# Decoder block with gated recurrence, retention, cross-attention and gated feed-forward

A Trainium2 kernel in raw Bass, and a series of changes to it. Each change is traced through the code, then its result is given.

The sync engine streams 260 pairs of weight panels into the four slots of `raw`; the scalar engine copies each panel to a rounded part `whi`, the vector engine subtracts to get `wlo`, and the tensor engine multiplies both parts in `narrow` and `wide`. Narrow results collect in PSUM banks 4 and 5, wide results in banks 0 to 3, and `bankA` and `bankB` serve transposes, scores and gates. Numbering the panel pairs as steps w, each vector step w but the last two brings `lo_done` to 2w + 6 in two splits, each tensor step w needs `lo_done` at 2w + 1 and 2w + 2 and brings `panels_used` to 2w + 2, and the scalar and vector `step` functions start on that count. Side work such as norms, the recurrent scan, rotations and softmax is hung before, between or after the two splits of a step. Order between engines comes only from counted semaphores, with `Chain` counting an engine's own dependent instructions.

## The inputs

The reference program's inputs, by name, type and shape:

~~~text
x: float32 [1, 256, 2048]
mem: float32 [1, 256, 2048]
positions: int32 [1, 256]
norm1_g: float32 [1, 2048]
w_in: float32 [1, 2048, 6144]
ret_g: float32 [1, 1024]
rg_conv_w: float32 [1, 4, 1024]
rg_conv_b: float32 [1, 1024]
rg_wa: float32 [1, 8, 128, 128]
rg_ba: float32 [1, 8, 128]
rg_wx: float32 [1, 8, 128, 128]
rg_bx: float32 [1, 8, 128]
rg_lambda: float32 [1, 1024]
w_out: float32 [1, 2048, 2048]
norm2_g: float32 [1, 2048]
norm_mem_g: float32 [1, 2048]
xa_wq: float32 [1, 2048, 2048]
xa_wk: float32 [1, 2048, 2048]
xa_wv: float32 [1, 2048, 2048]
xa_wo: float32 [1, 2048, 2048]
norm3_g: float32 [1, 2048]
ffn_w_up: float32 [1, 2048, 11264]
ffn_conv_w: float32 [1, 3, 11264]
ffn_conv_b: float32 [1, 11264]
ffn_w_down: float32 [1, 5632, 2048]
final_g: float32 [2048]
~~~

## The kernel

This version passes the check below. Parts that the changes do not touch are left out, as marked.

~~~python
from contextlib import ExitStack
import numpy as np
import concourse.bass as bass
from concourse import mybir
F32 = mybir.dt.float32
F32R = mybir.dt.float32r
I32 = mybir.dt.int32
ALU = mybir.AluOpType
ACT = mybir.ActivationFunctionType
AX_X = mybir.AxisListType.X
ds = bass.ds
P = 128
D = 2048
T = 256
TT = T // P
KT = D // P
R = 1024
RH = 4
RD = R // RH
LB = 8
XH = 4
XD = D // XH
FF = 5632
EPS = 1e-6
NF = FF // P
GF = 4
NG = NF // GF
CG = 512
NCG = D // CG
C_VM, C_KM = 0, 16
C_YU = C_KM + KT
C_V = C_YU + 16
C_H = C_V + 8
C_OP = C_H + 6 * RH
C_Q = C_OP + 16
C_XO = C_Q + KT
C_F = C_XO + 16
NC = C_F + 2 * NF + NF
W_KM, W_YU, W_H, W_Q, W_F = 0, 16, 32, 56, 72
PAN = 1024
WIDE_ORDER = ((0, 0), (0, 1), (0, 2), (1, 0), (1, 1), (1, 2), (0, 3), (1, 3))
MEM_PIECES = ((0, 2), (2, 4), (4, 8), (8, 12), (12, 16))
O_GM, O_G1, O_G2, O_G3 = 0, KT, 2 * KT, 3 * KT
O_RETG = 4 * KT
O_CW = O_RETG + R // P
O_CB = O_CW + 4 * LB
O_BA, O_BX, O_LAM = O_CB + LB, O_CB + 2 * LB, O_CB + 3 * LB
O_INV = O_LAM + LB
O_FC = O_INV + 1
NCOL = O_FC + 4 * 2 * NF
class Chain:
    def __init__(self, eng, sem):
        self.eng, self.sem, self.base, self.n, self.reg, self.per = eng, sem, 0, 0, 0, 0
    def value(self):
        return self.reg * self.per + (self.base + self.n)
    def link(self, ins):
        ins.then_inc(self.sem, 1)
        self.n += 1
        self.eng.wait_ge(self.sem, self.value())
    def mark(self, ins):
        ins.then_inc(self.sem, 1)
        self.n += 1
    def wait(self):
        self.eng.wait_ge(self.sem, self.value())
    def enter(self, reg, per, start=0):
        self.base += self.n - start * per
        self.n, self.reg, self.per, self.start = 0, reg, per, start
    def leave(self, end):
        assert self.n == self.per, (self.n, self.per)
        self.base += end * self.per
        self.n, self.reg, self.per = 0, 0, 0
def build(nc, stream, cols, xin, memin, xt_in, memt_in, pos, gates, decay, ident_in, gfin_in, out):
    with ExitStack() as ctx:
        def sb(name, shape, dt=F32):
            return ctx.enter_context(nc.sbuf_tensor(name, shape, dt))
        def sem(name):
            return ctx.enter_context(nc.semaphore(name))
# ... lines 78 to 112 left out
        ps = ctx.enter_context(nc.psum_tensor("ps", [P, 8, 512], F32))
        bankA, bankB = ps[:, 6, :], ps[:, 7, :]
        raw_landed = [sem(f"raw_landed{i}") for i in range(4)]
        hi_done, lo_done, panels_used = sem("hi_done"), sem("lo_done"), sem("panels_used")
        hl_copied = sem("hl_copied")
        par_in, ident_in_s, pos_in, mask_in, fpar_in = (sem(n) for n in ("par_in", "id_in", "pos_in", "mask_in", "fpar_in"))
        mem_in = [sem(f"mem_in{i}") for i in range(len(MEM_PIECES))]
        mem_rows_in, x_rows_in, halves_set = sem("mem_rows_in"), sem("x_rows_in"), sem("halves_set")
        ones_set = sem("ones_set")
        chain_v, chain_a = sem("chain_v"), sem("chain_a")
        mt_hi, mt_lo = sem("mt_hi"), sem("mt_lo")
        ss_done, ms_ready, rt_ready, diag_ready, row_done, row_read = (
            sem(n) for n in ("ss_done", "ms_ready", "rt_ready", "diag_ready", "row_done", "row_read"))
        x_in, xt_hi, xt_lo = sem("x_in"), sem("xt_hi"), sem("xt_lo")
        gw_in, un_ready, uc0_done, uc_ready, yn_ready, gates_done, i_ready = (
            sem(n) for n in ("gw_in", "un_ready", "uc0_done", "uc_ready", "yn_ready", "gates_done", "i_ready"))
        trig_r, trig_s, lam_e0, lam_e1 = sem("trig_r"), sem("trig_s"), sem("lam_e0"), sem("lam_e1")
        lru_s, lru_h, lru_hi, lru_lo = sem("lru_s"), sem("lru_h"), sem("lru_hi"), sem("lru_lo")
        qk_ready, s_done, sm_ready, r_done, ssr_done, msr_ready, rtr_ready, rn_ready = (
            sem(n) for n in ("qk_ready", "s_done", "sm_ready", "r_done", "ssr_done", "msr_ready", "rtr_ready", "rn_ready"))
        t_done, ret_o, ret_hi, ret_lo, g_ready, sg_done = (
            sem(n) for n in ("t_done", "ret_o", "ret_hi", "ret_lo", "g_ready", "sg_done"))
        xres_in, gfin_sem = sem("xres_in"), sem("gfin_in")
        stage_ready, stage_kept, nt_tr, nt_hi, nt_lo = (
            sem(n) for n in ("stage_ready", "stage_kept", "nt_tr", "nt_hi", "nt_lo"))
        qT_ready, sc_done, nb_ready, p_ready, pt_done, pT_ready, pv_done, rden_ready = (
            sem(n) for n in ("qT_ready", "sc_done", "nb_ready", "p_ready", "pt_done", "pT_ready", "pv_done", "rden_ready"))
        on0_ready, on1_ready, ot_done, ot_hi, ot_lo = (
            sem(n) for n in ("on0_ready", "on1_ready", "ot_done", "ot_hi", "ot_lo"))
        up_ready, cv_done, cva_ready, sil_done, hh_ready, hh_hi, hh_lo = (
            sem(n) for n in ("up_ready", "cv_done", "cva_ready", "sil_done", "hh_ready", "hh_hi", "hh_lo"))
        fin_added, fin_rms, out_sem = sem("fin_added"), sem("fin_rms"), sem("out_sem")
        out_ready = [sem("out_ready_dve"), sem("out_ready_act")]
        def f32(ap):
            return ap.bitcast(F32)
        def two(bank):
            return bank.rearrange("p (a b) -> p a b", a=2)
        block = ctx.enter_context(nc.Block())
        @block.sync
        def _(sp):
            for s in range(4):
                sp.dma_start(raw[:, s, :], stream[s]).then_inc(raw_landed[s], 16)
            with sp.Fori(1, NC // 2) as m:
                for s in range(4):
                    sp.wait_ge(lo_done, 4 * m + (s - 3))
                    sp.dma_start(raw[:, s, :], stream[4 * m + s]).then_inc(raw_landed[s], 16)
            for n in range(2):
                for tt in range(TT):
                    sp.wait_ge(out_ready[tt], n + 1)
                    sp.dma_start(out[tt * P:(tt + 1) * P, n * R:(n + 1) * R],
                                 zout[:, tt, n * R:(n + 1) * R]).then_inc(out_sem, 16)
            sp.wait_ge(out_sem, 16 * 2 * TT)
        @block.gpsimd
        def _(pool):
            nc.gpsimd.memset(ones[:], 1.0).then_inc(ones_set, 1)
            pool.wait_ge(lru_lo, LB)
            pool.dma_start(xres[:], xin.rearrange("(t p) d -> p t d", p=P)).then_inc(xres_in, 16)
            pool.dma_start(gfin, gfin_in).then_inc(gfin_sem, 16)
        @block.tensor
        def _(pe):
            def mm(o, l, r, start, stop):
                return nc.tensor.matmul(o, l, r, start=start, stop=stop, skip_group_check=True)
            def narrow(m, pr, lhs, at={}):
                acc = ps[:, 4 + pr, :]
                for s in range(2):
                    pe.wait_ge(lo_done, 4 * m + (2 * pr + s + 1))
                    for k in range(8):
                        kk = 8 * s + k
                        if kk in at:
                            at[kk]()
                        w = slice(k * P, (k + 1) * P)
                        mm(acc, whi[:, 2 * pr + s, w], lhs[:, kk].rearrange("p a b -> p (a b)"), kk == 0, False)
                        last = mm(acc[:, :T], wlo[:, 2 * pr + s, w], lhs[:, kk, 0, :], False, kk == KT - 1)
                    last.then_inc(panels_used, 1)
            def wide(m, pr, lhs, kts, banks, start, stop, mid=None):
                for s in range(2):
                    pe.wait_ge(lo_done, 4 * m + (2 * pr + s + 1))
                    for k in range(2):
                        kt = kts[2 * s + k]
                        w = slice(k * CG, (k + 1) * CG)
                        hi, lo = whi[:, 2 * pr + s, w], wlo[:, 2 * pr + s, w]
                        first, end = start and s + k == 0, stop and s + k == 2
                        for tt in range(TT):
                            x_hi = lhs[:, kt, 0, tt * P:(tt + 1) * P]
                            x_lo = lhs[:, kt, 1, tt * P:(tt + 1) * P]
                            o = ps[:, banks + tt, :]
                            mm(o, x_hi, hi, first, False)
                            mm(o, x_hi, lo, False, False)
                            last = mm(o, x_lo, hi, False, end)
                    last.then_inc(panels_used, 1)
                    if s == 0 and mid:
                        mid()
            def row_of(n):
                pe.wait_ge(diag_ready, n + 1)
                for tt in range(TT):
                    last = mm(bankA[:, tt * P:(tt + 1) * P], ones[:], tmp[:, 6, tt * P:(tt + 1) * P], True, True)
                last.then_inc(row_done, 1)
            def norm_tr(g):
                pe.wait_ge(stage_ready, 2 * g + 2)
                for j in range(4):
                    if j % 2 == 0 and not isinstance(g, int) or g > 0:
                        pe.wait_ge(nt_lo, 4 * g - 2 + j // 2 * 2)
                    bank = bankA if j < 2 else bankB
                    for tt in range(TT):
                        last = nc.tensor.transpose(bank[:, (j % 2) * T + tt * P:(j % 2) * T + (tt + 1) * P],
                                                   stage[:, g % 2, tt, j * P:(j + 1) * P], ident[:])
                    if j % 2:
                        last.then_inc(nt_tr, 1)
            def vm_at(n):
                if n == 5:
                    pe.wait_ge(ones_set, 1)
                    row_of(0)
                elif n == 10:
                    row_of(1)
            for n in range(16):
                g, kp = WIDE_ORDER[n % 8]
                if n in (0, 1, 2, 6):
                    pe.wait_ge(mt_lo, 4 * kp + 4)
                wide(n // 2, n % 2, mixT, range(4 * kp, 4 * kp + 4), 2 * g, kp == 0, kp == 3,
                     (lambda n=n: vm_at(n)) if n in (5, 10) else None)
            with pe.Fori(0, KT // 2) as i:
                for pr in range(2):
                    narrow(C_KM // 2 + i, pr, mixT)
            pe.wait_ge(xt_lo, KT)
            with pe.Fori(0, LB) as n:
                narrow(C_YU // 2 + n, 0, xT)
                narrow(C_YU // 2 + n, 1, xT)
                pe.wait_ge(uc_ready, n + 1)
                pe.wait_ge(gw_in, 16 * n + 16)
                mm(bankA[:, :T], gw[:, :P], scr[:, 3, :], True, True)
                mm(bankA[:, T:], gw[:, P:], scr[:, 3, :], True, True).then_inc(gates_done, 1)
            for n, (g, kp) in enumerate(WIDE_ORDER):
                wide(C_V // 2 + n // 2, n % 2, xT, range(4 * kp, 4 * kp + 4), 2 * g, kp == 0, kp == 3)
            def ret_scores(h):
                pe.wait_ge(qk_ready, 4 * h + 4)
                for e in range(2):
                    mm(bankA[:, :T], scr[:, 2 + e, :P], scr[:, e, :], e == 0, e == 1)
                for e in range(2):
                    last = mm(bankA[:, T:T + P], scr[:, 2 + e, P:], scr[:, e, P:], e == 0, e == 1)
                last.then_inc(s_done, 1)
            def ret_out(h):
                pe.wait_ge(sm_ready, 2 * h + 2)
# ... lines 255 to 281 left out
            for half in range(2):
                for n, (g, kp) in enumerate(WIDE_ORDER):
                    k0 = (8, 12, 0, 4)[kp]
                    if half == 0 and n == 1:
                        ret_tr(RH)
                    if half == 0:
                        if kp < 2:
                            pe.wait_ge(lru_lo, 4 * kp + 4)
                        else:
                            pe.wait_ge(ret_lo, 4 * (kp - 1))
                    mid = (lambda g=2 * half - 1 + n // 7: norm_tr(g)) if n == 7 or (n == 0 and half) else None
                    wide(C_OP // 2 + 4 * half + n // 2, n % 2, mixT, range(k0, k0 + 4), 2 * g, kp == 0, kp == 3, mid)
            NEXT = {4: lambda: norm_tr(3), 8: lambda: pe.wait_ge(nt_lo, 12), 12: lambda: pe.wait_ge(nt_lo, KT)}
            def scores(h1):
                pe.wait_ge(qT_ready, 4 * h1)
                for tt in range(TT):
                    for f in range(4):
                        last = mm(bankA[:, tt * T:(tt + 1) * T], tmp[:, f, tt * P:(tt + 1) * P],
                                  kT[:, (h1 - 1) * 4 + f, :], f == 0, f == 3)
                last.then_inc(sc_done, 1)
            def probs_tr(h1):
                pe.wait_ge(p_ready, 2 * h1)
                for mt in range(2):
                    for tt in range(TT):
                        last = nc.tensor.transpose(bankB[:, mt * T + tt * P:mt * T + (tt + 1) * P],
                                                   scr[:, tt, mt * P:(mt + 1) * P], ident[:])
                last.then_inc(pt_done, 1)
            def attend(h1):
# ... lines 310 to 325 left out
            ATT = (scores, probs_tr, attend, attend_tr)
            pe.wait_ge(nt_lo, 8)
            for j in range(4):
                narrow(C_Q // 2 + j // 2, j % 2, xT, {} if j else NEXT)
# ... lines 330 to 332 left out
            for half in range(2):
                for n, (g, kp) in enumerate(WIDE_ORDER):
                    if half == 0:
                        pe.wait_ge(ot_lo, 2 * kp + 2)
                    mid = None
                    if half == 0 and n < 4:
                        mid = lambda f=ATT[n]: f(XH)
                    elif n == 7 or (n == 0 and half):
                        mid = lambda g=4 + 2 * half - 1 + n // 7: norm_tr(g)
                    wide(C_XO // 2 + 4 * half + n // 2, n % 2, mixT, range(4 * kp, 4 * kp + 4), 2 * g, kp == 0, kp == 3, mid)
            def up(m, n=2 * GF, at={}):
                for j in range(n):
                    narrow(m + j // 2, j % 2, xT, {} if j else at)
            def down(m, g, k0=0):
                pe.wait_ge(hh_lo, GF * g)
                for n in range(NCG):
                    wide(m + n // 2, n % 2, mixT, range(k0, k0 + GF), 2 * (n % 2), True, True)
            pe.wait_ge(nt_lo, KT + 8)
            NEXT = {4: lambda: norm_tr(7), 8: lambda: pe.wait_ge(nt_lo, KT + 12), 12: lambda: pe.wait_ge(nt_lo, 2 * KT)}
            narrow(C_F // 2, 0, xT, NEXT)
            narrow(C_F // 2, 1, xT, {4: lambda: row_of(2)})
            up(C_F // 2 + 1, 2 * GF - 2)
            with pe.Fori(1, NG - 1) as g:
                m = C_F // 2 - 2 + 6 * g
                up(m, 2)
                down(m + 1, g)
                up(m + 3, 6)
            up(NC // 2 - 8)
            down(NC // 2 - 4, NG - 1)
            down(NC // 2 - 2, NG, GF)
        @block.scalar
        def _(act):
            ch = Chain(act, chain_a)
            A = nc.scalar.activation
            def split(m, pr, s):
                act.wait_ge(raw_landed[2 * pr + s], 16 * m + 32)
                act.wait_ge(panels_used, 4 * m + (2 * pr + s + 1))
                A(whi[:, 2 * pr + s, :], raw[:, 2 * pr + s, :], ACT.Copy).then_inc(hi_done, 1)
            def step(m, pr, do0=None, do1=None, do2=None, splits=True):
                act.wait_ge(panels_used, 4 * m + (2 * pr + 2))
                if do0:
                    do0()
                if splits:
                    split(m, pr, 0)
                if do1:
                    do1()
                if splits:
                    split(m, pr, 1)
                if do2:
                    do2()
            def copy_hl(pr):
                A(hl[:, pr, :], ps[:, 4 + pr, T:], ACT.Copy).then_inc(hl_copied, 1)
            def sqrt_ms(n):
                act.wait_ge(ms_ready, n + 1)
                A(sm_[:, 1, :], sm_[:, 0, :], ACT.Sqrt).then_inc(rt_ready, 1)
            def hi_tiles(src, dst, gain, f0, s):
                for j in range(2):
                    A(dst[:, f0 + j, 0, :], src[:, j, :], ACT.Copy,
                      scale=par[:, ds(f0 + (gain + j), 1)]).then_inc(s, 1)
            act.dma_start(par[:, :O_FC], cols[:, :O_FC]).then_inc(par_in, 16)
            for r, (k0, k1) in enumerate(MEM_PIECES):
                act.dma_start(kT[:, k0:k1, :], memt_in[:, k0:k1, :]).then_inc(mem_in[r], 16)
            act.dma_start(ident[:], ident_in).then_inc(ident_in_s, 16)
            act.dma_start(scr[:, 2, :].bitcast(I32), pos).then_inc(pos_in, 16)
            for tt in range(TT):
                act.dma_start(mem_rows[tt], memin[tt * P:(tt + 1) * P, :]).then_inc(mem_rows_in, 16)
            act.wait_ge(par_in, 16)
            def mem_hi(r):
                act.wait_ge(mem_in[r], 16)
                for f in range(*MEM_PIECES[r]):
                    A(mixT[:, f, 0, :], kT[:, f, :], ACT.Copy, scale=par[:, O_GM + f:O_GM + f + 1]).then_inc(mt_hi, 1)
            def first(s):
                act.wait_ge(raw_landed[s], 16)
                A(whi[:, s, :], raw[:, s, :], ACT.Copy).then_inc(hi_done, 1)
            mem_hi(0)
            first(0)
# ... lines 409 to 413 left out
            def row_squares(rows, junk_of):
                for tt in range(TT):
                    ch.link(A(junk_of[tt], rows[tt], ACT.Square, accum_out=ssum[:, tt, 0:1]))
                A(sm_[:, 2, :], ssum[:, :, 0], ACT.Copy).then_inc(ss_done, 1)
            def mem_squares():
                act.wait_ge(mem_rows_in, 32)
                row_squares(mem_rows, mem_rows)
            def load_x_rows():
                act.dma_start(xres[:], xin.rearrange("(t p) d -> p t d", p=P)).then_inc(x_rows_in, 16)
                act.dma_start(par[:, O_FC:], cols[:, O_FC:]).then_inc(fpar_in, 16)
                sqrt_ms(0)
            def x_squares():
                act.wait_ge(x_rows_in, 16)
                row_squares([xres[:, tt, :] for tt in range(TT)], [xres[:, tt, :] for tt in range(TT)])
            def lam_exp():
                act.wait_ge(lam_e0, 1)
                A(lg[:, 1, :], lg[:, 0, :], ACT.Exp, scale=-1.0).then_inc(lam_e1, 1)
            def sines():
                act.wait_ge(trig_r, 1)
                A(tmp[:, 4, :], tmp[:, 3, :], ACT.Sin).then_inc(trig_s, 1)
                A(tmp[:, 5, :], tmp[:, 3, :], ACT.Sin, scale=0.5).then_inc(trig_s, 1)
# ... lines 435 to 438 left out
            with act.Fori(0, KT // 2) as i:
                def load_x():
                    act.wait_ge(lo_done, 4 * i + (2 * C_KM + 4))
                    act.dma_start(xstage, xt_in[:, ds(2 * i, 2), :]).then_inc(x_in, 16)
                    copy_hl(0)
                def x_hi():
                    act.wait_ge(x_in, 16 * i + 16)
                    hi_tiles(xstage, xT, O_G1, 2 * i, xt_hi)
# ... lines 447 to 450 left out
            with act.Fori(0, LB) as n:
                ch.reg = n
                def u0():
                    act.dma_start(gw, gates[n]).then_inc(gw_in, 16)
                    copy_hl(0)
                def u1():
                    act.wait_ge(un_ready, n + 1)
                    A(scr[:, 3, :], scr[:, 2, :], ACT.Identity, scale=par[:, ds(4 * n + (O_CW + 3), 1)],
                      bias=par[:, ds(n + O_CB, 1)]).then_inc(uc0_done, 1)
                def y1():
                    act.wait_ge(gates_done, n + 1)
                    ch.link(A(scr[:, 4, :], bankA[:, :T], ACT.Tanh, scale=0.5, bias=half[:, ds(n, 1)]))
                    A(scr[:, 5, :], bankA[:, T:], ACT.Tanh, scale=0.5, bias=half[:, ds(n + LB, 1)]).then_inc(i_ready, 1)
                    ch.mark(A(lru_t[:, n, :], scr[:, 4, :], ACT.Tanh, scale=cs[:, ds(n, 1)], bias=cs[:, ds(n, 1)]))
                def y2():
                    act.wait_ge(yn_ready, n + 1)
                    A(gel[:, n, :], scr[:, 6, :], ACT.Gelu_apprx_tanh)
                step(C_YU // 2 + n, 0, u0, u1)
                step(C_YU // 2 + n, 1, lambda: copy_hl(1), y1, y2)
            ch.leave(LB)
            act.dma_start(dmask[:], decay).then_inc(mask_in, 16)
            def lru_root(n):
                if not isinstance(n, int) or n > 0:
                    act.wait_ge(lru_h, n)
                A(tmp[:, 4, :], lru_t[:, n, :], ACT.Sqrt, scale=-1.0).then_inc(lru_s, 1)
            def lru_part(n):
                act.wait_ge(lru_h, n + 1)
                A(mixT[:, LB + n, 0, :], tmp[:, 5, :], ACT.Copy).then_inc(lru_hi, 1)
            ch.wait()
            for n in range(8):
# ... lines 481 to 484 left out
            def silus(h1):
                act.wait_ge(g_ready, 2 * h1)
                for e in range(2):
                    A(scrg[:, 2 + e, :], scrg[:, e, :], ACT.Tanh, scale=0.5).then_inc(sg_done, 1)
            def ret_parts(h1):
                act.wait_ge(ret_o, 2 * h1)
                for e in range(2):
                    A(mixT[:, 2 * (h1 - 1) + e, 0, :], scr[:, 6 + e, :], ACT.Copy).then_inc(ret_hi, 1)
# ... lines 493 to 499 left out
            def ret_root(h):
                act.wait_ge(msr_ready, h + 1)
                A(sm_[:, 6, :], sm_[:, 5, :], ACT.Sqrt).then_inc(rtr_ready, 1)
# ... lines 503 to 521 left out
            def norm_hi(g, gain):
                for b in range(2):
                    act.wait_ge(nt_tr, 2 * g + b + 1)
                    hi_tiles(two((bankA, bankB)[b]), xT, gain, (4 * g + 2 * b) % KT, nt_hi)
# ... lines 526 to 538 left out
            def exps(h):
                act.wait_ge(nb_ready, h + 1)
                for tt in range(TT):
                    A(scr[:, tt, :], bankA[:, tt * T:(tt + 1) * T], ACT.Exp, scale=sm_[:, 4, tt:tt + 1],
                      bias=sm_[:, 6, tt:tt + 1], accum_out=sm_[:, 7, tt:tt + 1]).then_inc(p_ready, 1)
            def scale_out(h1):
                act.wait_ge(pv_done, h1)
                act.wait_ge(rden_ready, h1)
                A(scr[:, 6:8, :].rearrange("p a b -> p (a b)"), bankB, ACT.Copy, scale=sm_[:, 3, 1:2]).then_inc(on1_ready, 1)
            def out_parts(h1):
                act.wait_ge(ot_done, h1)
                for b in range(2):
                    A(mixT[:, ds(4 * h1 + (2 * b - 4), 2), 0, :], two((bankA, bankB)[b]), ACT.Copy).then_inc(ot_hi, 1)
            def q_head(h, tail):
                m = C_Q // 2 + 2 * h
# ... lines 554 to 562 left out
            def last_tap(u, ab):
                act.wait_ge(up_ready, u + 1)
                A(tmp[:, 2 + ab, :], tmp[:, ab, :], ACT.Identity, scale=par[:, ds(4 * u + (O_FC + 2), 1)],
                  bias=par[:, ds(4 * u + (O_FC + 3), 1)]).then_inc(cv_done, 1)
            def silu(q):
                act.wait_ge(cva_ready, q + 1)
                A(tmp[:, 4, :], tmp[:, 2, :], ACT.Silu).then_inc(sil_done, 1)
            def hidden_hi(q, k, k0=0):
                act.wait_ge(hh_ready, q + 1)
                A(mixT[:, k0 + k, 0, :], hold[:, k % 2, :], ACT.Copy).then_inc(hh_hi, 1)
            hold = scr[:, 0:2, :]
            def pair(m, g, k, hi_now, k0=0):
                u, q = 8 * g + 2 * k, 4 * g + k
                step(m, 0, lambda: copy_hl(0), lambda: last_tap(u, 0), lambda: silu(q))
                step(m, 1, lambda: copy_hl(1), lambda: last_tap(u + 1, 1),
                     (lambda: hidden_hi(q, k, k0)) if hi_now else None)
# ... lines 579 to 592 left out
            def squares(n):
                for tt in range(TT):
                    act.wait_ge(fin_added, 2 * NCG * (NG - 1) + 2 * n + tt + 1)
                    if n + tt:
                        act.wait_ge(ss_done, 2 + 2 * n + tt)
# ... lines 598 to 603 left out
            sqrt_ms(4)
            act.wait_ge(fin_rms, 1)
            for n in range(2):
                A(zout[:, 1, n * R:(n + 1) * R], zout[:, 1, n * R:(n + 1) * R], ACT.Copy,
                  scale=rcol[:, 4, 1:2]).then_inc(out_ready[1], 1)
        @block.vector
        def _(dve):
            V = nc.vector
            ch = Chain(dve, chain_v)
            def split(m, pr, s):
                dve.wait_ge(hi_done, 4 * m + (2 * pr + s + 5))
                V.tensor_tensor(wlo[:, 2 * pr + s, :], raw[:, 2 * pr + s, :], f32(whi[:, 2 * pr + s, :]),
                                ALU.subtract).then_inc(lo_done, 1)
            def step(m, pr, do0=None, do1=None, do2=None, splits=True):
                dve.wait_ge(panels_used, 4 * m + (2 * pr + 2))
                if do0:
                    do0()
                if splits:
                    split(m, pr, 0)
                if do1:
                    do1()
                if splits:
                    split(m, pr, 1)
                if do2:
                    do2()
            def narrow_sum(w, pr, dst):
                dve.wait_ge(hl_copied, w + 1)
                return V.tensor_tensor(dst, ps[:, 4 + pr, :T], hl[:, pr, :], ALU.add)
            def lo_tiles(src, dst, gain, f0, s):
                for j in range(2):
                    V.scalar_tensor_tensor(out=dst[:, f0 + j, 1, :], in0=src[:, j, :],
                                           scalar=par[:, ds(f0 + (gain + j), 1)], in1=f32(dst[:, f0 + j, 0, :]),
                                           op0=ALU.mult, op1=ALU.subtract).then_inc(s, 1)
            def mean_of(src):
                V.tensor_scalar(sm_[:, 0, :], src, 1.0 / D, EPS, ALU.mult, ALU.add).then_inc(ms_ready, 1)
            def inv_root(n):
                dve.wait_ge(rt_ready, n + 1)
                ch.link(V.reciprocal(rcol[:, n, :], sm_[:, 1, :]))
            def diag_of(n, k):
                for tt in range(TT):
                    last = V.tensor_scalar(tmp[:, 6, tt * P:(tt + 1) * P], ident[:], rcol[:, n, tt:tt + 1], None, ALU.mult)
                last.then_inc(diag_ready, 1)
            def read_row(k, dst=row[:]):
                dve.wait_ge(row_done, k + 1)
                V.tensor_copy(dst, bankA[:, :T]).then_inc(row_read, 1)
                dve.wait_ge(row_read, k + 1)
            dve.wait_ge(par_in, 16)
            def mem_lo(r):
                for f in range(*MEM_PIECES[r]):
                    dve.wait_ge(mt_hi, f + 1)
                    V.scalar_tensor_tensor(out=mixT[:, f, 1, :], in0=kT[:, f, :], scalar=par[:, O_GM + f:O_GM + f + 1],
                                           in1=f32(mixT[:, f, 0, :]), op0=ALU.mult, op1=ALU.subtract).then_inc(mt_lo, 1)
            def first(s):
                dve.wait_ge(hi_done, s + 1)
                V.tensor_tensor(wlo[:, s, :], raw[:, s, :], f32(whi[:, s, :]), ALU.subtract).then_inc(lo_done, 1)
            mem_lo(0)
            first(0)
            mem_lo(1)
# ... lines 662 to 664 left out
            first(3)
            def rms(n):
                dve.wait_ge(ss_done, n + 1)
                mean_of(sm_[:, 2, :])
                inv_root(n)
                dve.wait_ge(ident_in_s, 16)
                if n:
                    dve.wait_ge(row_read, n)
                diag_of(n, n)
            def abs_lambda():
                lam = par[:, O_LAM:O_LAM + LB]
                ch.link(V.tensor_scalar(lg[:, 2, :], lam, -1.0, None, ALU.mult))
                V.tensor_tensor(lg[:, 0, :], lam, lg[:, 2, :], ALU.max).then_inc(lam_e0, 1)
# ... lines 678 to 695 left out
            def angles():
                dve.wait_ge(pos_in, 16)
                ch.link(V.tensor_copy(tmp[:, 0, :], scr[:, 2, :].bitcast(I32)))
                ch.link(V.tensor_scalar(tmp[:, 0, :], tmp[:, 0, :], par[:, O_INV:O_INV + 1], None, ALU.mult))
# ... lines 700 to 705 left out
            def cosines():
                dve.wait_ge(trig_s, 2)
                ch.link(V.tensor_tensor(tmp[:, 5, :], tmp[:, 5, :], tmp[:, 5, :], ALU.mult))
                ch.link(V.tensor_scalar(tmp[:, 5, :], tmp[:, 5, :], -2.0, 1.0, ALU.mult, ALU.add))
            def cos_sin():
                V.tensor_tensor(csr[:, 0, :], tmp[:, 5, :], row[:], ALU.mult)
                ch.link(V.tensor_tensor(csr[:, 1, :], tmp[:, 4, :], row[:], ALU.mult))
            TWO_PI = two_pi_parts()
            ROUND = 1.5 * 2.0 ** 23
            PI_IN = float(np.nextafter(np.float32(np.pi), np.float32(0)))
            def vm_out(g):
                for tt in range(TT):
                    V.tensor_scalar(vm[:, tt, g * CG:(g + 1) * CG], ps[:, 2 * (g % 2) + tt, :], rcol[:, 0, tt:tt + 1],
                                    None, ALU.mult)
            side = {0: lambda: mem_lo(3), 1: lambda: mem_lo(4), 3: lambda: rms(0), 5: lambda: read_row(0, row_mem),
                    8: lambda: rms(1), 9: abs_lambda, 10: lambda: read_row(1), 11: log_sigmoid, 12: angles, 13: cosines}
            for n in range(16):
                g = {6: 0, 7: 1, 14: 2, 15: 3}.get(n)
                step(n // 2, n % 2, None if g is None else lambda: vm_out(g), side.get(n))
            ch.enter(0, 2)
            with dve.Fori(0, KT // 2) as i:
                ch.reg = i
                def key(pr):
                    ch.link(narrow_sum(W_KM + 2 * i + pr, pr, tmp[:, pr, :]))
                    V.tensor_tensor(kT[:, 2 * i + pr, :], tmp[:, pr, :], row_mem, ALU.mult)
                def x_lo():
                    dve.wait_ge(xt_hi, 2 * i + 2)
                    lo_tiles(xstage, xT, O_G1, 2 * i, xt_lo)
                step(C_KM // 2 + i, 0, lambda: key(0))
                step(C_KM // 2 + i, 1, lambda: key(1), x_lo)
            ch.leave(KT // 2)
            dve.wait_ge(lo_done, 2 * (C_YU + 2))
            cos_sin()
            ch.enter(0, 4)
            with dve.Fori(0, LB) as n:
                ch.reg = n
                def u0():
                    ch.link(narrow_sum(W_YU + 2 * n, 0, tmp[:, 0, :]))
                    V.tensor_tensor(scr[:, 2, :], tmp[:, 0, :], row[:], ALU.mult).then_inc(un_ready, 1)
                def u1():
                    dve.wait_ge(uc0_done, n + 1)
                    for tap in (2, 1, 0):
                        sh = 3 - tap
# ... lines 749 to 751 left out
                        if tap:
                            ch.link(ins)
                    ins.then_inc(uc_ready, 1)
                def y0():
                    ch.link(narrow_sum(W_YU + 2 * n + 1, 1, tmp[:, 1, :]))
                    V.tensor_tensor(scr[:, 6, :], tmp[:, 1, :], row[:], ALU.mult).then_inc(yn_ready, 1)
                def y1():
                    dve.wait_ge(i_ready, n + 1)
                    dve.wait_ge(uc_ready, n + 1)
                    V.scalar_tensor_tensor(out=lru_gx[:, n, :], in0=scr[:, 5, :], scalar=1.0, in1=scr[:, 3, :],
                                           op0=ALU.add, op1=ALU.mult)
# ... lines 763 to 773 left out
            def lru_coef(n):
                ch.link(V.tensor_scalar(tmp[:, 2, :], lru_t[:, n, :], -1.0, 1.0, ALU.mult, ALU.add))
                ch.link(V.reciprocal(tmp[:, 3, :], tmp[:, 2, :]))
                ch.link(V.tensor_scalar(tmp[:, 2, :], tmp[:, 3, :], 2.0, -1.0, ALU.mult, ALU.add))
            def lru_scan(n):
# ... lines 779 to 781 left out
                ch.link(V.tensor_tensor_scan(lru_t[:, n, :], tmp[:, 2, :], tmp[:, 3, :], 0.0, ALU.mult, ALU.add))
                V.tensor_tensor(tmp[:, 5, :], lru_t[:, n, :], gel[:, n, :], ALU.mult).then_inc(lru_h, 1)
            def lru_split(n):
                dve.wait_ge(lru_hi, n + 1)
                V.tensor_tensor(mixT[:, LB + n, 1, :], tmp[:, 5, :], f32(mixT[:, LB + n, 0, :]), ALU.subtract).then_inc(lru_lo, 1)
            def v_out(g):
                for tt in range(TT):
                    V.tensor_scalar(vbuf[:, tt, g * CG:(g + 1) * CG], ps[:, 2 * g + tt, :], rcol[:, 1, tt:tt + 1],
                                    None, ALU.mult)
            for n in range(8):
                do0 = (lambda: v_out(n - 6)) if n >= 6 else None
                if n % 2:
                    step(C_V // 2 + n // 2, 1, do0, lambda: lru_scan(n // 2), lambda: lru_split(n // 2))
                else:
                    step(C_V // 2 + n // 2, 0, do0, lambda: lru_coef(n // 2))
            def mask_scores(h):
                dve.wait_ge(s_done, h + 1)
                s0 = scr[:, 4:6, :].rearrange("p a b -> p (a b)")
                V.tensor_tensor(s0[:, :T], bankA[:, :T], dmask[:, h, :], ALU.mult).then_inc(sm_ready, 1)
                V.tensor_tensor(s0[:, T:T + P], bankA[:, T:T + P], dmask[:, h, :P], ALU.mult).then_inc(sm_ready, 1)
            def ret_mean(h):
                dve.wait_ge(ssr_done, 2 * h + 2)
# ... lines 804 to 820 left out
            def ret_split(h1):
                for e in range(2):
                    dve.wait_ge(ret_hi, 2 * h1 - 1 + e)
                    V.tensor_tensor(mixT[:, 2 * (h1 - 1) + e, 1, :], scr[:, 6 + e, :],
                                    f32(mixT[:, 2 * (h1 - 1) + e, 0, :]), ALU.subtract).then_inc(ret_lo, 1)
            def gate_in(h, e, w, pr):
                ch.link(narrow_sum(w, pr, tmp[:, e, :]))
                V.tensor_tensor(scrg[:, e, :], tmp[:, e, :], row[:], ALU.mult).then_inc(g_ready, 1)
            def head(h, tail):
                m, w, n = C_H // 2 + 3 * h, W_H + 6 * h, LB // 2 + h
                def q1(w, d):
                    ch.link(narrow_sum(w, 1, tmp[:, 1, :]))
                    rotate(d)
# ... lines 834 to 853 left out
            def norm_lo(g, gain):
                for b in range(2):
                    dve.wait_ge(nt_hi, 4 * g + 2 * b + 2)
                    lo_tiles(two((bankA, bankB)[b]), xT, gain, (4 * g + 2 * b) % KT, nt_lo)
# ... lines 858 to 867 left out
            def wait_xres():
                dve.wait_ge(xres_in, 16)
            def rms_of_stage(n):
                dve.wait_ge(stage_kept, 16 * (n - 1))
                ch.link(V.tensor_reduce(sm_[:, 3, :], ssum[:, :, 0:4], AX_X, ALU.add))
                mean_of(sm_[:, 3, :])
                inv_root(n)
            wide_norm(C_OP, 0, O_G2, {(0, 0): lambda: ret_gate(RH), (0, 5): wait_xres}, {(0, 0): lambda: ret_split(RH)})
            def q_scale():
                rms_of_stage(2)
                V.tensor_scalar(sm_[:, 4, :], rcol[:, 2, :], XD ** -0.5, None, ALU.mult)
                ch.link(V.tensor_scalar(sm_[:, 5, :], rcol[:, 2, :], -XD ** -0.5, None, ALU.mult))
            def softmax_max(h):
                dve.wait_ge(sc_done, h + 1)
                ch.link(V.tensor_reduce(sm_[:, 2, :], two(bankA), AX_X, ALU.max))
                V.tensor_tensor(sm_[:, 6, :], sm_[:, 2, :], sm_[:, 5, :], ALU.mult).then_inc(nb_ready, 1)
            def copy_probs(h1):
                dve.wait_ge(pt_done, h1)
                V.tensor_copy(scr[:, 2:4, :].rearrange("p a b -> p (a b)"), bankB).then_inc(pT_ready, 1)
                dve.wait_ge(p_ready, 2 * h1)
                V.reciprocal(sm_[:, 3, :], sm_[:, 7, :]).then_inc(rden_ready, 1)
# ... lines 889 to 901 left out
                def q(j):
                    narrow_sum(w + j, j % 2, tmp[:, j, :]).then_inc(qT_ready, 1)
# ... lines 904 to 917 left out
            def up(u, ab, w):
                ch.link(narrow_sum(w, ab, tmp[:, 5, :]))
                V.tensor_tensor(tmp[:, ab, :], tmp[:, 5, :], row[:], ALU.mult).then_inc(up_ready, 1)
            def taps(u, ab):
                dve.wait_ge(cv_done, u + 1)
# ... lines 923 to 931 left out
            def hidden(q, k):
                dve.wait_ge(sil_done, q + 1)
                V.tensor_tensor(hold[:, k % 2, :], tmp[:, 4, :], tmp[:, 3, :], ALU.mult).then_inc(hh_ready, 1)
            def hidden_lo(q, k, k0=0):
                dve.wait_ge(hh_hi, q + 1)
                V.tensor_tensor(mixT[:, k0 + k, 1, :], hold[:, k % 2, :], f32(mixT[:, k0 + k, 0, :]),
                                ALU.subtract).then_inc(hh_lo, 1)
            hold = scr[:, 0:2, :]
            def pair(m, g, k, lo_now, first=None, k0=0):
                u, q, w = 8 * g + 2 * k, 4 * g + k, W_F + 8 * g + 2 * k
                def up_a():
                    if first:
                        first()
                    up(u, 0, w)
                def b1():
                    taps(u + 1, 1)
                    hidden(q, k)
                step(m, 0, up_a, lambda: taps(u, 0))
                step(m, 1, lambda: up(u + 1, 1, w + 1), b1, (lambda: hidden_lo(q, k, k0)) if lo_now else None)
            def add_down(n):
                for tt in range(TT):
                    x = xres[:, tt, n * CG:(n + 1) * CG]
                    V.tensor_tensor(x, ps[:, 2 * (n % 2) + tt, :], x, ALU.add).then_inc(fin_added, 1)
            def read_row2():
                read_row(2)
# ... lines 957 to 973 left out
            def times_gain(n):
                dve.wait_ge(fin_added, 2 * NCG * (NG - 1) + 2 * n + 2)
                for tt in range(TT):
                    cg = slice(n * CG, (n + 1) * CG)
                    ins = V.tensor_tensor(zout[:, tt, cg], xres[:, tt, cg], gfin[:, cg], ALU.mult)
                ch.mark(ins)
            for n in range(NCG):
                step(NC // 2 - 2 + n // 2, n % 2, lambda: add_down(n), lambda: times_gain(n), splits=n < 2)
            dve.wait_ge(ss_done, 2 + 2 * NCG)
            ch.link(V.tensor_reduce(sm_[:, 3, :], ssum[:, :, 0:4], AX_X, ALU.add))
            mean_of(sm_[:, 3, :])
            dve.wait_ge(rt_ready, 5)
            V.reciprocal(rcol[:, 4, :], sm_[:, 1, :]).then_inc(fin_rms, 1)
            dve.wait_ge(fin_rms, 1)
            for n in range(2):
                V.tensor_scalar(zout[:, 0, n * R:(n + 1) * R], zout[:, 0, n * R:(n + 1) * R], rcol[:, 4, 0:1], None,
                                ALU.mult).then_inc(out_ready[0], 1)
def two_pi_parts():
    rest, parts = 2 * np.pi, []
# ... lines 993 to 1005 left out
def narrow_chunks(w):
    k, n = w.shape
    return w.reshape(k // P, P, n // P, P).transpose(2, 1, 0, 3).reshape(n // P, P, k)
def wide_chunks(w):
    k, n = w.shape
    return w.reshape(k // 512, 4, P, n // CG, CG).transpose(0, 3, 2, 1, 4).reshape(k // 512, n // CG, P, 4 * CG)
def wide_stream(w, parts=(0, 1, 2, 3)):
    c = wide_chunks(w)
    return np.stack([c[parts[kp], 2 * i + g] for i in range(c.shape[1] // 2) for g, kp in WIDE_ORDER])
def transposed(x):
    return np.ascontiguousarray(x.reshape(T, KT, P).transpose(2, 1, 0))
# ... lines 1017 to 1034 left out
    def tiles(v):
        return v.reshape(-1, P).T
# ... lines 1037 to 1042 left out
def kernel(**inputs):
# ... lines 1044 to 1060 left out
    args = {n: nc.dram_tensor("in_" + n, v.shape, mybir.dt.from_np(v.dtype), kind="ExternalInput").ap()
            for n, v in arrays.items()}
    out = nc.dram_tensor("out_x", (T, D), F32, kind="ExternalOutput").ap()
# ... lines 1064 to 1067 left out
~~~

## The check

Each version is built for the chip and then run in the instruction-level simulator with its race detector on. The run must end, and the outputs must be finite and agree with the reference within bounds. A version can fail by a data race (a PSUM bank conflict among them), a semaphore race, a deadlock, NaN or inf, wrong values, a read of memory that it has not written, or a refusal by the build. The simulator fills memory that was never written with NaN and refuses most reads of bytes that still belong to an earlier tile.

## Change 1, to the kernel above

~~~diff
--- before.py
+++ after.py
@@ -165,6 +165,8 @@
         @block.gpsimd
         def _(pool):
             nc.gpsimd.memset(ones[:], 1.0).then_inc(ones_set, 1)
+            pool.dma_start(ident[:], ident_in).then_inc(ident_in_s, 16)
+            pool.dma_start(scr[:, 2, :].bitcast(I32), pos).then_inc(pos_in, 16)
             pool.wait_ge(lru_lo, LB)
             pool.dma_start(xres[:], xin.rearrange("(t p) d -> p t d", p=P)).then_inc(xres_in, 16)
             pool.dma_start(gfin, gfin_in).then_inc(gfin_sem, 16)
@@ -219,17 +221,17 @@
                     if j % 2:
                         last.then_inc(nt_tr, 1)
             def vm_at(n):
-                if n == 5:
+                if n == 6:
                     pe.wait_ge(ones_set, 1)
                     row_of(0)
-                elif n == 10:
+                elif n == 12:
                     row_of(1)
             for n in range(16):
                 g, kp = WIDE_ORDER[n % 8]
                 if n in (0, 1, 2, 6):
                     pe.wait_ge(mt_lo, 4 * kp + 4)
                 wide(n // 2, n % 2, mixT, range(4 * kp, 4 * kp + 4), 2 * g, kp == 0, kp == 3,
-                     (lambda n=n: vm_at(n)) if n in (5, 10) else None)
+                     (lambda n=n: vm_at(n)) if n in (6, 12) else None)
             with pe.Fori(0, KT // 2) as i:
                 for pr in range(2):
                     narrow(C_KM // 2 + i, pr, mixT)
~~~

The gpsimd queue gains loads of `ident` and of `pos` into `scr[:, 2, :]`, and the tensor engine's `row_of(0)` and `row_of(1)` move from steps 5 and 10 to 6 and 12. Two things are to be checked: whether `ident_in_s` and `pos_in` at 16 still mean that all writes to their buffers have landed, and whether `row_of` is reachable while `read_row` waits on `row_done`.

`pool.dma_start(ident[:], ident_in).then_inc(ident_in_s, 16)` follows one memset and no wait. The scalar queue still holds `act.dma_start(ident[:], ident_in).then_inc(ident_in_s, 16)`, behind its loads of `par` and five `kT` pieces, also without a wait. Both transfers write all of `ident`, so `ident_in_s` climbs to 32 while `rms` waits for 16. The Trainium skill's DMA page says that only a waited completion semaphore orders transfers, and that two in flight on one semaphore fill its count together. Sixteen can then be part of each, with rows of `ident` still being written when `diag_of` reads. `pos_in` and `scr[:, 2, :]` hold the same fault, met second because the scalar queue issues `pos` after `ident`.

Vector step 5 brings `lo_done` to 15 before `read_row(0, row_mem)` waits, and the first half of `wide` at step 6 needs 13. Step 10 brings it to 25, and step 12 needs 25. Both `row_of` calls are reached, so the two unordered writes of `ident` are what breaks this version.

Verdict: it fails with a data race.

Result: the version failed with a data race.

~~~text
RaceCondition: Single-core race (core 0)
WRITE(ident) without proper synchronization with prior op WRITE(ident) that updates id_in to 16, but this WRITE only waited on id_in >= 0. Both are SDMA packets (numbered per (queue, engine) ring, over the whole run, in the order their producers registered them): prior is packets on SWDGE queue 0 (qPoolDynamic) engines 0,1,2,3,4,5,6,7,8,9,10,11,12,13,14,15 (#0 on engine 0); current is packets on HWDGE queue of Activation (qActDynamicHW) engines 0,1,2,3,4,5,6,7,8,9,10,11,12,13,14,15 (#6 on engine 0): different DMA queues, and nothing but a waited semaphore orders packets across queues. Remedy:  [cut]
[cut]
~~~

## Change 2, to the kernel above

~~~diff
--- before.py
+++ after.py
@@ -141,7 +141,7 @@
             sem(n) for n in ("on0_ready", "on1_ready", "ot_done", "ot_hi", "ot_lo"))
         up_ready, cv_done, cva_ready, sil_done, hh_ready, hh_hi, hh_lo = (
             sem(n) for n in ("up_ready", "cv_done", "cva_ready", "sil_done", "hh_ready", "hh_hi", "hh_lo"))
-        fin_added, fin_rms, out_sem = sem("fin_added"), sem("fin_rms"), sem("out_sem")
+        fin_prod, fin_added, fin_rms, out_sem = sem("fin_prod"), sem("fin_added"), sem("fin_rms"), sem("out_sem")
         out_ready = [sem("out_ready_dve"), sem("out_ready_act")]
         def f32(ap):
             return ap.bitcast(F32)
@@ -150,15 +150,19 @@
         block = ctx.enter_context(nc.Block())
         @block.sync
         def _(sp):
-            for s in range(4):
-                sp.dma_start(raw[:, s, :], stream[s]).then_inc(raw_landed[s], 16)
+            for kind, i in (("mem", 0), ("w", 0), ("mem", 1), ("w", 1), ("w", 2), ("mem", 2), ("w", 3), ("mem", 3), ("mem", 4)):
+                if kind == "w":
+                    sp.dma_start(raw[:, i, :], stream[i]).then_inc(raw_landed[i], 16)
+                else:
+                    k0, k1 = MEM_PIECES[i]
+                    sp.dma_start(kT[:, k0:k1, :], memt_in[:, k0:k1, :]).then_inc(mem_in[i], 16)
             with sp.Fori(1, NC // 2) as m:
                 for s in range(4):
                     sp.wait_ge(lo_done, 4 * m + (s - 3))
                     sp.dma_start(raw[:, s, :], stream[4 * m + s]).then_inc(raw_landed[s], 16)
-            for n in range(2):
-                for tt in range(TT):
-                    sp.wait_ge(out_ready[tt], n + 1)
+            for tt in range(TT):
+                for n in range(2):
+                    sp.wait_ge(out_ready[n], tt + 1)
                     sp.dma_start(out[tt * P:(tt + 1) * P, n * R:(n + 1) * R],
                                  zout[:, tt, n * R:(n + 1) * R]).then_inc(out_sem, 16)
             sp.wait_ge(out_sem, 16 * 2 * TT)
~~~

The sync queue now interleaves loads of `kT` pieces with the first weight loads, the output loop is reordered with a new `out_ready` index, and a semaphore `fin_prod` is declared. Two things are to be checked: whether `mem_in[r]` at 16 guarantees that all writes to that piece of `kT` have landed, and whether each `out_ready[n]` wait covers the slice of `zout` then sent.

The new list starts with `("mem", 0)`, so the sync queue issues `kT[:, 0:2, :]` first, with an increment on `mem_in[0]` and no wait. The scalar queue's loop `for r, (k0, k1) in enumerate(MEM_PIECES):` still issues the same five pieces after `par`, also with no wait. Each byte of `kT` thus has two writers on two queues, each `mem_in[r]` climbs to 32, and `mem_hi(r)` waits for 16. The Trainium skill's DMA page leaves transfers unordered until a full completion count has been waited for, so neither write follows the other, and the 16 can be made of increments from both.

In the output loop `tt` = 0, `n` = 1 waits for `out_ready[1]` at 1, the scalar engine's scaling of `zout[:, 1, :R]`, then sends `zout[:, 0, R:2 * R]`, whose vector write is the second increment of `out_ready[0]`. That slice is uncovered: a second fault, at the kernel's end. `kT` is written at its start, so its race is met first.

Verdict: it fails with a data race.

Result: the version failed with a data race.

~~~text
RaceCondition: Single-core race (core 0)
WRITE(kT) without proper synchronization with prior op WRITE(kT) that updates mem_in0 to 16, but this WRITE only waited on mem_in0 >= 0. Both are SDMA packets (numbered per (queue, engine) ring, over the whole run, in the order their producers registered them): prior is packets on HWDGE queue of SP (qSPDynamicHW) engines 0,1,2,3,4,5,6,7,8,9,10,11,12,13,14,15 (#0 on engine 0); current is packets on HWDGE queue of Activation (qActDynamicHW) engines 0,1,2,3,4,5,6,7,8,9,10,11,12,13,14,15 (#1 on engine 0): different DMA queues, and nothing but a waited semaphore orders packets across queues. Remedy [cut]
[cut]
~~~

## Change 3, to the kernel above

~~~diff
--- before.py
+++ after.py
@@ -124,8 +124,8 @@
         ss_done, ms_ready, rt_ready, diag_ready, row_done, row_read = (
             sem(n) for n in ("ss_done", "ms_ready", "rt_ready", "diag_ready", "row_done", "row_read"))
         x_in, xt_hi, xt_lo = sem("x_in"), sem("xt_hi"), sem("xt_lo")
-        gw_in, un_ready, uc0_done, uc_ready, yn_ready, gates_done, i_ready = (
-            sem(n) for n in ("gw_in", "un_ready", "uc0_done", "uc_ready", "yn_ready", "gates_done", "i_ready"))
+        gw_in, un_ready, uc0_done, uc_ready, yn_ready, gates_done, i_ready, gel_done = (
+            sem(n) for n in ("gw_in", "un_ready", "uc0_done", "uc_ready", "yn_ready", "gates_done", "i_ready", "gel_done"))
         trig_r, trig_s, lam_e0, lam_e1 = sem("trig_r"), sem("trig_s"), sem("lam_e0"), sem("lam_e1")
         lru_s, lru_h, lru_hi, lru_lo = sem("lru_s"), sem("lru_h"), sem("lru_hi"), sem("lru_lo")
         qk_ready, s_done, sm_ready, r_done, ssr_done, msr_ready, rtr_ready, rn_ready = (
@@ -464,7 +464,7 @@
                     ch.mark(A(lru_t[:, n, :], scr[:, 4, :], ACT.Tanh, scale=cs[:, ds(n, 1)], bias=cs[:, ds(n, 1)]))
                 def y2():
                     act.wait_ge(yn_ready, n + 1)
-                    A(gel[:, n, :], scr[:, 6, :], ACT.Gelu_apprx_tanh)
+                    A(gel[:, n, :], scr[:, 6, :], ACT.Gelu_apprx_tanh).then_inc(gel_done, 1)
                 step(C_YU // 2 + n, 0, u0, u1)
                 step(C_YU // 2 + n, 1, lambda: copy_hl(1), y1, y2)
             ch.leave(LB)
@@ -717,7 +717,7 @@
                 for tt in range(TT):
                     V.tensor_scalar(vm[:, tt, g * CG:(g + 1) * CG], ps[:, 2 * (g % 2) + tt, :], rcol[:, 0, tt:tt + 1],
                                     None, ALU.mult)
-            side = {0: lambda: mem_lo(3), 1: lambda: mem_lo(4), 3: lambda: rms(0), 5: lambda: read_row(0, row_mem),
+            side = {0: lambda: mem_lo(3), 1: lambda: mem_lo(4), 3: lambda: rms(0), 4: lambda: read_row(0, row_mem),
                     8: lambda: rms(1), 9: abs_lambda, 10: lambda: read_row(1), 11: log_sigmoid, 12: angles, 13: cosines}
             for n in range(16):
                 g = {6: 0, 7: 1, 14: 2, 15: 3}.get(n)
~~~

The Gelu activation now increments a new semaphore `gel_done`, and the vector engine calls `read_row(0, row_mem)` at step 4 instead of step 5. Two things are to be checked: whether the tensor engine can reach `row_of(0)` and raise `row_done` while the vector engine waits inside step 4, and whether the added increment of `gel_done` leaves every existing wait and semaphore count valid.

Vector step 3 runs `rms(0)`, whose `diag_of` raises `diag_ready` to 1. In step 4 the first split brings `lo_done` from 12 to 13, and then `read_row(0, row_mem)` waits for `row_done` at 1. The tensor engine calls `row_of(0)` in the middle of `wide` at n = 5, which has asked for `lo_done` at 11 by then; n = 4 asks for 9 and 10. All are below 13 and `diag_ready` is already up, so `row_done` comes. The copy moves ahead of step 4's second split and step 5's first split, which touch `raw`, `whi` and `wlo`; `rms(1)` in step 8 and `row_of(1)` at n = 10 still follow it.

`gel_done` is declared by this diff and raised once per pass, eight times in all, and the diff adds no wait on it. `ch` counts `chain_a` by `ch.link` and `ch.mark` alone, and `y2` calls neither, so `ch.leave(LB)` finds the same counts. Every wait keeps its value.

Verdict: it passes the check.

Result: the version passed the check.

## Change 4, on top of change 3

~~~diff
--- before.py
+++ after.py
@@ -717,7 +717,7 @@
                 for tt in range(TT):
                     V.tensor_scalar(vm[:, tt, g * CG:(g + 1) * CG], ps[:, 2 * (g % 2) + tt, :], rcol[:, 0, tt:tt + 1],
                                     None, ALU.mult)
-            side = {0: lambda: mem_lo(3), 1: lambda: mem_lo(4), 3: lambda: rms(0), 4: lambda: read_row(0, row_mem),
+            side = {0: lambda: mem_lo(3), 1: lambda: mem_lo(4), 3: lambda: rms(0), 5: lambda: read_row(0, row_mem),
                     8: lambda: rms(1), 9: abs_lambda, 10: lambda: read_row(1), 11: log_sigmoid, 12: angles, 13: cosines}
             for n in range(16):
                 g = {6: 0, 7: 1, 14: 2, 15: 3}.get(n)
@@ -734,8 +734,6 @@
                 step(C_KM // 2 + i, 0, lambda: key(0))
                 step(C_KM // 2 + i, 1, lambda: key(1), x_lo)
             ch.leave(KT // 2)
-            dve.wait_ge(lo_done, 2 * (C_YU + 2))
-            cos_sin()
             ch.enter(0, 4)
             with dve.Fori(0, LB) as n:
                 ch.reg = n
@@ -788,6 +786,7 @@
                 for tt in range(TT):
                     V.tensor_scalar(vbuf[:, tt, g * CG:(g + 1) * CG], ps[:, 2 * g + tt, :], rcol[:, 1, tt:tt + 1],
                                     None, ALU.mult)
+            cos_sin()
             for n in range(8):
                 do0 = (lambda: v_out(n - 6)) if n >= 6 else None
                 if n % 2:
~~~

`read_row(0, row_mem)` returns to step 5, the `lo_done` wait before `cos_sin` is removed, and `cos_sin` moves from before the `LB` loop to just before the `C_V` steps. Two things are to be checked: whether `tmp[:, 4, :]` and `tmp[:, 5, :]` still hold the sine and cosine, unwritten by `lru_root` or others, when `cos_sin` reads them, and whether `row_done` arrives for step 5.

`cos_sin` now reads `tmp[:, 5, :]` and `tmp[:, 4, :]` after vector step 47, the last of the `LB` loop. The scalar engine's `lru_root(n)` writes `tmp[:, 4, :]` with a Sqrt, and its wait on `lru_h` is skipped for n = 0. Ahead of that write stand `ch.wait()`, a count of the scalar engine's own chain, and the gate of its step: step 48 asks for `panels_used` at 98. The tensor engine reaches that on `lo_done` at 98, which the vector engine raises in step 46. That comes before `cos_sin`, so this gate does not place the Sqrt after the multiply that makes `csr[:, 1, :]`. The square root can replace the sine while it is read, on a chip too.

`read_row(0, row_mem)` in step 5 waits with `lo_done` at 15, and `row_of(0)` inside n = 5 needs 11, so `row_done` arrives. The unordered write of `tmp[:, 4, :]` makes this version race.

Verdict: it fails with a data race.

Result: the version failed with a data race.

~~~text
RaceCondition: Single-core race (core 0)
WRITE(tmp) without proper synchronization with prior op READ(tmp) which is DVE instruction #286, but this WRITE is only synchronized with DVE instructions through #281.
Prior Instruction I-6211 : DVE TensorTensor out=[dt.float32@csr_set+256:[[512, 128], [1, 256]]] in=[dt.float32@tmp_set+1024:[[1792, 128], [1, 256]], dt.float32@row_set:[[256, 128], [1, 256]]] op=AluOpType.mult  update:S[chain_v]++1
Current Instruction I-4380 : ACT Activation out=[dt.float32@tmp_set+1024:[[1792, 128], [1, 256]]] in=[dt.float32@xres_set:[[4096, 128], [1, 256]], 0, -1, 0] func=ActivationFunctionType.Sqrt  update:S[lru_s]++1
~~~

## Change 5, on top of change 3

~~~diff
--- before.py
+++ after.py
@@ -717,7 +717,7 @@
                 for tt in range(TT):
                     V.tensor_scalar(vm[:, tt, g * CG:(g + 1) * CG], ps[:, 2 * (g % 2) + tt, :], rcol[:, 0, tt:tt + 1],
                                     None, ALU.mult)
-            side = {0: lambda: mem_lo(3), 1: lambda: mem_lo(4), 3: lambda: rms(0), 4: lambda: read_row(0, row_mem),
+            side = {0: lambda: mem_lo(3), 1: lambda: mem_lo(4), 3: lambda: rms(0), 5: lambda: read_row(0, row_mem),
                     8: lambda: rms(1), 9: abs_lambda, 10: lambda: read_row(1), 11: log_sigmoid, 12: angles, 13: cosines}
             for n in range(16):
                 g = {6: 0, 7: 1, 14: 2, 15: 3}.get(n)
@@ -788,6 +788,7 @@
                 for tt in range(TT):
                     V.tensor_scalar(vbuf[:, tt, g * CG:(g + 1) * CG], ps[:, 2 * g + tt, :], rcol[:, 1, tt:tt + 1],
                                     None, ALU.mult)
+            cos_sin()
             for n in range(8):
                 do0 = (lambda: v_out(n - 6)) if n >= 6 else None
                 if n % 2:
~~~

`read_row(0, row_mem)` returns to step 5, and a second call of `cos_sin` is added just before the `C_V` steps while the first call stays. Two things are to be checked: whether step 5 can receive `row_done` without holding back the tensor engine, and whether the second `cos_sin` reads `tmp[:, 4, :]` and `tmp[:, 5, :]` with the trigonometric values intact and ordered against the scalar engine's `lru_root`.

Vector step 5's first split brings `lo_done` to 15 before `read_row(0, row_mem)` waits. The tensor engine needs 11 for the half of n = 5 that precedes `row_of(0)`, and `diag_ready` was raised in step 3. `row_done` arrives and the tensor engine is not held back.

The second `cos_sin` stands between vector steps 47 and 48 and reads `tmp[:, 4, :]` again. The first increment of `lo_done` behind it is step 48's, to 101. The scalar engine's `lru_root(0)` writes the same `tmp[:, 4, :]`; its `act.wait_ge(lru_h, n)` is skipped for n = 0. The scalar steps 48 and 49 that open its loop wait for `panels_used` at 98 and 100, and `wide` supplies these on `lo_done` at 98 and 100. The `LB` loop's closing wait on the vector engine, `act.wait_ge(yn_ready, n + 1)`, is met in vector step 47. All of these precede the second call, so the Sqrt is unordered against its read of the sine, which can be overwritten in mid-read: a race.

Verdict: it fails with a data race.

Result: the version failed with a data race.

~~~text
RaceCondition: Single-core race (core 0)
WRITE(tmp) without proper synchronization with prior op READ(tmp) which is DVE instruction #288, but this WRITE is only synchronized with DVE instructions through #283.
Prior Instruction I-6215 : DVE TensorTensor out=[dt.float32@csr_set+256:[[512, 128], [1, 256]]] in=[dt.float32@tmp_set+1024:[[1792, 128], [1, 256]], dt.float32@row_set:[[256, 128], [1, 256]]] op=AluOpType.mult  update:S[chain_v]++1
Current Instruction I-4380 : ACT Activation out=[dt.float32@tmp_set+1024:[[1792, 128], [1, 256]]] in=[dt.float32@xres_set:[[4096, 128], [1, 256]], 0, -1, 0] func=ActivationFunctionType.Sqrt  update:S[lru_s]++1
~~~

## Change 6, to the kernel above

~~~diff
--- before.py
+++ after.py
@@ -233,16 +233,20 @@
             with pe.Fori(0, KT // 2) as i:
                 for pr in range(2):
                     narrow(C_KM // 2 + i, pr, mixT)
-            pe.wait_ge(xt_lo, KT)
-            with pe.Fori(0, LB) as n:
-                narrow(C_YU // 2 + n, 0, xT)
-                narrow(C_YU // 2 + n, 1, xT)
-                pe.wait_ge(uc_ready, n + 1)
-                pe.wait_ge(gw_in, 16 * n + 16)
+            def gates_of(n1):
+                pe.wait_ge(uc_ready, n1)
+                pe.wait_ge(gw_in, 16 * n1)
                 mm(bankA[:, :T], gw[:, :P], scr[:, 3, :], True, True)
                 mm(bankA[:, T:], gw[:, P:], scr[:, 3, :], True, True).then_inc(gates_done, 1)
+            pe.wait_ge(xt_lo, KT - 2)
+            narrow(C_YU // 2, 0, xT, {KT - 2: lambda: pe.wait_ge(xt_lo, KT)})
+            narrow(C_YU // 2, 1, xT)
+            with pe.Fori(1, LB) as n:
+                narrow(C_YU // 2 + n, 0, xT, {6: lambda: gates_of(n)})
+                narrow(C_YU // 2 + n, 1, xT)
             for n, (g, kp) in enumerate(WIDE_ORDER):
-                wide(C_V // 2 + n // 2, n % 2, xT, range(4 * kp, 4 * kp + 4), 2 * g, kp == 0, kp == 3)
+                wide(C_V // 2 + n // 2, n % 2, xT, range(4 * kp, 4 * kp + 4), 2 * g, kp == 0, kp == 3,
+                     None if n else lambda: gates_of(LB))
             def ret_scores(h):
                 pe.wait_ge(qk_ready, 4 * h + 4)
                 for e in range(2):
@@ -291,7 +295,8 @@
                             pe.wait_ge(ret_lo, 4 * (kp - 1))
                     mid = (lambda g=2 * half - 1 + n // 7: norm_tr(g)) if n == 7 or (n == 0 and half) else None
                     wide(C_OP // 2 + 4 * half + n // 2, n % 2, mixT, range(k0, k0 + 4), 2 * g, kp == 0, kp == 3, mid)
-            NEXT = {4: lambda: norm_tr(3), 8: lambda: pe.wait_ge(nt_lo, 12), 12: lambda: pe.wait_ge(nt_lo, KT)}
+            NEXT = {6: lambda: norm_tr(3), 8: lambda: pe.wait_ge(nt_lo, 12), 12: lambda: pe.wait_ge(nt_lo, 14),
+                    14: lambda: pe.wait_ge(nt_lo, KT)}
             def scores(h1):
                 pe.wait_ge(qT_ready, 4 * h1)
                 for tt in range(TT):
@@ -343,14 +348,15 @@
             def up(m, n=2 * GF, at={}):
                 for j in range(n):
                     narrow(m + j // 2, j % 2, xT, {} if j else at)
-            def down(m, g, k0=0):
+            def down(m, g, k0=0, groups=NCG):
                 pe.wait_ge(hh_lo, GF * g)
-                for n in range(NCG):
+                for n in range(groups):
                     wide(m + n // 2, n % 2, mixT, range(k0, k0 + GF), 2 * (n % 2), True, True)
             pe.wait_ge(nt_lo, KT + 8)
-            NEXT = {4: lambda: norm_tr(7), 8: lambda: pe.wait_ge(nt_lo, KT + 12), 12: lambda: pe.wait_ge(nt_lo, 2 * KT)}
+            NEXT = {6: lambda: norm_tr(7), 8: lambda: pe.wait_ge(nt_lo, KT + 12), 12: lambda: pe.wait_ge(nt_lo, KT + 14),
+                    14: lambda: pe.wait_ge(nt_lo, 2 * KT)}
             narrow(C_F // 2, 0, xT, NEXT)
-            narrow(C_F // 2, 1, xT, {4: lambda: row_of(2)})
+            narrow(C_F // 2, 1, xT, {7: lambda: row_of(2)})
             up(C_F // 2 + 1, 2 * GF - 2)
             with pe.Fori(1, NG - 1) as g:
                 m = C_F // 2 - 2 + 6 * g
~~~

The gate matmuls become `gates_of` and run inside the following projection, `xT` is awaited in smaller pieces, `norm_tr` and `row_of(2)` move later, and `down` gains a `groups` parameter. Two things are to be checked: whether `gates_of` is reachable without splits held behind `gates_done`, and whether `gw`, `scr[:, 3, :]` and `bankA` stay untouched by others until each delayed use ends.

The scalar `y1` of pass n - 1 waits for `gates_done` at n between the two splits of step 31 + 2n; the vector `y1` waits there with `lo_done` at 67 + 4n. `gates_of(n)` stands at `kk` = 6 of the next `narrow`, which has asked for 65 + 4n. `gates_of(LB)` follows a half of `wide` that asks for 97, with 99 raised. `uc_ready` at n and `gw_in` at 16n come from step 30 + 2n. Each call is reached.

Pass n reloads `gw` in `u0` and rewrites `scr[:, 3, :]` in `u1`, both behind the scalar `y1` of pass n - 1 and so behind `gates_done` at n. `gates_of(n + 1)` rewrites `bankA` after `uc_ready` at n + 1, raised after the vector engine waited for `i_ready` at n, which the last read of `bankA` raises.

`kk` = 14 waits for `xt_lo` at 16 before tiles 14 and 15, and both `NEXT` tables split likewise. `norm_tr` and `row_of(2)` stay in the same first halves. `groups` defaults to `NCG`.

Verdict: it passes the check.

Result: the version passed the check.
